# A change to a kernel

A Trainium2 kernel in Tile. Each change is traced through the code before it is run; then its result is given, and at the end why.

## The reference

~~~python
import math
import jax, jax.numpy as jnp
from jax import lax
import numpy as np
D_MODEL = 1024
BATCH = 1
SEQ = 2048
DEPTH = 1
HEAD_DIM = 128
HEADS_PER_GROUP = 4
DILATED_GROUPS = ((128, 1), (512, 4), (2048, 16))
N_GROUPS = 3
N_ATTN_HEADS = N_GROUPS * HEADS_PER_GROUP
QKV_WIDTH = N_ATTN_HEADS * HEAD_DIM
ATTN_WIDTH = HEADS_PER_GROUP * HEAD_DIM
CONV_WIDTH = D_MODEL
CONV_K = 3
N_BUCKETS = 32
MAX_EXACT = 16
MAX_DISTANCE = 2048
BLOCK = 128
DEEPNORM_ALPHA = (2.0 * DEPTH) ** 0.25
DEEPNORM_BETA = (8.0 * DEPTH) ** -0.25
LN_EPS = 1e-5
NEG_INF = -1e30
COL_WIDTHS = (QKV_WIDTH, QKV_WIDTH, QKV_WIDTH, ATTN_WIDTH,
              CONV_WIDTH, CONV_WIDTH, CONV_WIDTH, CONV_WIDTH,
              D_MODEL, D_MODEL)
IN_COLS = 4 * QKV_WIDTH // 4 * 3 // 3 * 1 * 3 + ATTN_WIDTH + 4 * CONV_WIDTH + 2 * D_MODEL
kernel_name = "hybrid_dilated_attn_shortconv_gated_merge"
def _split_cols(proj):
    offsets = []
    acc = 0
    for w in COL_WIDTHS[:-1]:
        acc += w
        offsets.append(acc)
    return jnp.split(proj, offsets, axis=-1)
def _t5_bucket(dist):
    n = jnp.maximum(dist, 1).astype(jnp.float32)
    large = MAX_EXACT + (jnp.log(n / MAX_EXACT) / math.log(MAX_DISTANCE / MAX_EXACT)
                         * (N_BUCKETS - MAX_EXACT)).astype(jnp.int32)
    large = jnp.minimum(large, N_BUCKETS - 1)
    return jnp.where(dist < MAX_EXACT, dist, large)
def _dilated_group_attention(q, k, v, bias_tab, window, dilation):
    bsz, seq, n_h, e = q.shape
    sub_len = seq // dilation
    n_blk = -(-sub_len // BLOCK)
    sub_pad = n_blk * BLOCK
    n_steps = window // dilation
    def to_sub(t):
        t = t.reshape(bsz, sub_len, dilation, n_h, e).transpose(0, 2, 3, 1, 4)
        return jnp.pad(t, ((0, 0), (0, 0), (0, 0), (0, sub_pad - sub_len), (0, 0)))
    def band(t):
        t = jnp.pad(t, ((0, 0), (0, 0), (0, 0), (BLOCK, 0), (0, 0)))
        t = t.reshape(bsz, dilation, n_h, n_blk + 1, BLOCK, e)
        return jnp.concatenate([t[:, :, :, :-1], t[:, :, :, 1:]], axis=4)
    qb = to_sub(q).reshape(bsz, dilation, n_h, n_blk, BLOCK, e)
    kb = band(to_sub(k))
    vb = band(to_sub(v))
    a_idx = jnp.arange(BLOCK)[:, None]
    b_idx = jnp.arange(2 * BLOCK)[None, :]
    steps = a_idx + BLOCK - b_idx
    key_sub = jnp.arange(n_blk)[:, None, None] * BLOCK - BLOCK + b_idx[None]
    valid = ((steps >= 0) & (steps <= n_steps))[None] & (key_sub >= 0)
    bucket = _t5_bucket(jnp.maximum(steps, 0) * dilation)
    bias = bias_tab[bucket].transpose(2, 0, 1).astype(jnp.float32)
    s = jnp.einsum('bdhnqe,bdhnke->bdhnqk', qb, kb).astype(jnp.float32) * (HEAD_DIM ** -0.5)
    s = s + bias[None, None, :, None]
    s = jnp.where(valid[None, None, None], s, NEG_INF)
    lse = jax.nn.logsumexp(s, axis=-1)
    p = jnp.exp(s - lse[..., None]).astype(v.dtype)
    o = jnp.einsum('bdhnqk,bdhnke->bdhnqe', p, vb)
    o = o.reshape(bsz, dilation, n_h, sub_pad, e)[:, :, :, :sub_len]
    lse = lse.reshape(bsz, dilation, n_h, sub_pad)[..., :sub_len]
    o = o.transpose(0, 3, 1, 2, 4).reshape(bsz, seq, n_h, e)
    lse = lse.transpose(0, 3, 1, 2).reshape(bsz, seq, n_h)
    return o, lse
def _layer_norm(x, g, b):
    xf = x.astype(jnp.float32)
    mu = jnp.mean(xf, axis=-1, keepdims=True)
    var = jnp.mean(jnp.square(xf - mu), axis=-1, keepdims=True)
    return ((xf - mu) * lax.rsqrt(var + LN_EPS) * g + b).astype(x.dtype)
def setup_inputs(seed: int = 0) -> dict:
    key = jax.random.key(seed)
    ks = jax.random.split(key, 14)
    f32 = jnp.float32
    x = jax.random.normal(ks[0], (BATCH, SEQ, D_MODEL), f32)
    c = jax.random.normal(ks[1], (BATCH, D_MODEL), f32)
    w_ada = jax.random.normal(ks[2], (DEPTH, D_MODEL, 3 * D_MODEL), f32) * (0.1 * D_MODEL ** -0.5)
    b_ada = jax.random.normal(ks[3], (DEPTH, 3 * D_MODEL), f32) * 0.01
    n_cols = sum(COL_WIDTHS)
    col_scale = np.ones((n_cols,), np.float32)
    col_scale[2 * QKV_WIDTH:3 * QKV_WIDTH] = DEEPNORM_BETA
    w_in = jax.random.normal(ks[4], (DEPTH, D_MODEL, n_cols), f32) * (D_MODEL ** -0.5) * jnp.asarray(col_scale)
    conv_w = jax.random.normal(ks[5], (DEPTH, CONV_K, CONV_WIDTH), f32) * (CONV_K ** -0.5)
    conv_b = jax.random.normal(ks[6], (DEPTH, CONV_WIDTH), f32) * 0.01
    rel_bias = jax.random.normal(ks[7], (N_BUCKETS, N_ATTN_HEADS), f32) * 0.5
    w_attn_out = jax.random.normal(ks[8], (DEPTH, ATTN_WIDTH, D_MODEL), f32) * (ATTN_WIDTH ** -0.5) * DEEPNORM_BETA
    w_conv_out = jax.random.normal(ks[9], (DEPTH, CONV_WIDTH, D_MODEL), f32) * (CONV_WIDTH ** -0.5) * DEEPNORM_BETA
    w_o = jax.random.normal(ks[10], (DEPTH, D_MODEL, D_MODEL), f32) * (D_MODEL ** -0.5) * DEEPNORM_BETA
    ln_g = 1.0 + jax.random.normal(ks[11], (DEPTH, D_MODEL), f32) * 0.01
    ln_b = jax.random.normal(ks[12], (DEPTH, D_MODEL), f32) * 0.01
    return {"x": x, "c": c, "w_ada": w_ada, "b_ada": b_ada, "w_in": w_in,
            "conv_w": conv_w, "conv_b": conv_b, "rel_bias": rel_bias,
            "w_attn_out": w_attn_out, "w_conv_out": w_conv_out, "w_o": w_o,
            "ln_g": ln_g, "ln_b": ln_b}
def reference(x, c, w_ada, b_ada, w_in, conv_w, conv_b, rel_bias,
              w_attn_out, w_conv_out, w_o, ln_g, ln_b):
    bsz, seq, _ = x.shape
    for layer in range(DEPTH):
        mod = jax.nn.silu(c) @ w_ada[layer] + b_ada[layer]
        shift, scale, gate = jnp.split(mod, 3, axis=-1)
        h = x * (1.0 + scale[:, None]) + shift[:, None]
        proj = h @ w_in[layer]
        q, k, v, g_attn, u, b_gate, c_gate, g_conv, m_attn, m_conv = _split_cols(proj)
        q = q.reshape(bsz, seq, N_ATTN_HEADS, HEAD_DIM)
        k = k.reshape(bsz, seq, N_ATTN_HEADS, HEAD_DIM)
        v = v.reshape(bsz, seq, N_ATTN_HEADS, HEAD_DIM)
        outs, lses = [], []
        for gi, (window, dilation) in enumerate(DILATED_GROUPS):
            hs = slice(gi * HEADS_PER_GROUP, (gi + 1) * HEADS_PER_GROUP)
            o_g, lse_g = _dilated_group_attention(q[:, :, hs], k[:, :, hs], v[:, :, hs],
                                                  rel_bias[:, hs], window, dilation)
            outs.append(o_g)
            lses.append(lse_g)
        o_all = jnp.stack(outs, axis=0)
        wts = jax.nn.softmax(jnp.stack(lses, axis=0), axis=0)
        o = jnp.sum(wts[..., None].astype(o_all.dtype) * o_all, axis=0).reshape(bsz, seq, ATTN_WIDTH)
        a_out = (o * jax.nn.silu(g_attn)) @ w_attn_out[layer]
        z = c_gate * u
        zp = jnp.pad(z, ((0, 0), (CONV_K - 1, 0), (0, 0)))
        cw = conv_w[layer]
        y_conv = (cw[0] * zp[:, :-2] + cw[1] * zp[:, 1:-1] + cw[2] * zp[:, 2:]) + conv_b[layer]
        s_out = (b_gate * y_conv * jax.nn.silu(g_conv)) @ w_conv_out[layer]
        merged = jax.nn.sigmoid(m_attn) * a_out + jax.nn.sigmoid(m_conv) * s_out
        y = merged @ w_o[layer]
        x = _layer_norm(DEEPNORM_ALPHA * x + (1.0 + gate[:, None]) * y, ln_g[layer], ln_b[layer])
    return x
_drawn_inputs = setup_inputs
def setup_inputs(seed=0):
    import zlib
    import numpy as np
    out = dict(_drawn_inputs(seed))
    spreads = {}
    factors = {'c': 3.084,
     'w_ada': 3.014,
     'b_ada': 8.0,
     'conv_b': 27.478,
     'rel_bias': 8.0,
     'w_attn_out': 7.581,
     'ln_g': 32.143,
     'ln_b': 32.633}
    for name, (base, spread) in spreads.items():
        noise = np.random.default_rng([zlib.crc32(name.encode()), seed]).standard_normal(out[name].shape)
        drawn = base * np.exp(spread * noise) if base else spread * noise
        out[name] = __import__('jax').numpy.asarray(drawn.astype(out[name].dtype))
    for name, factor in factors.items():
        out[name] = (out[name] * factor).astype(out[name].dtype)
    return out
~~~

## The kernel

This version passes the check below. Parts that the changes do not touch are left out, as marked.

~~~python
import math
from contextlib import ExitStack, contextmanager
import numpy as np
import concourse.bass as bass
import concourse.tile as tile
from concourse import mybir
from concourse.masks import make_identity
from concourse._compat import with_exitstack
F32 = mybir.dt.float32
F32R = mybir.dt.float32r
AF = mybir.ActivationFunctionType
ALU = mybir.AluOpType
AX = mybir.AxisListType
P = 128
DM = 1024
SEQ = 2048
KT = DM // P
CH = 512
NCH = SEQ // CH
NH = 4
DILATIONS = (1, 4, 16)
N_BUCKETS = 32
MAX_EXACT = 16
MAX_DISTANCE = 2048
QSCALE = 128.0 ** -0.5
ALPHA = 2.0 ** 0.25
# ... lines 27 to 32 stand in the diff
    y = np.arange(LAG)
    u = 255 - y
    ok = (u >= 0) & (u <= 128)
    for g, dil in enumerate(DILATIONS):
        dist = np.maximum(u, 0) * dil
        n = np.maximum(dist, 1).astype(np.float32)
        large = MAX_EXACT + (np.log(n / np.float32(MAX_EXACT)) / np.float32(math.log(MAX_DISTANCE / MAX_EXACT))
                             * np.float32(N_BUCKETS - MAX_EXACT)).astype(np.int32)
        b = np.where(dist < MAX_EXACT, dist, np.minimum(large, N_BUCKETS - 1))
        oh[b[ok], g, y[ok]] = -1.0
# ... lines 43 to 49 stand in the diff
        return psum1.tile([P, CH], F32, tag=tag, bufs=bufs, name=tag)
    def load_raw(src):
        raw = wp.tile([P, DM], F32, name="raw", bufs=2)
        SP.dma_start(raw, src)
        return raw
    def split_unit(raw):
        hi = wp.tile([P, DM], F32R, name="whi", bufs=4)
        lo = wp.tile([P, DM], F32R, name="wlo", bufs=4)
        split(hi, lo, raw)
        return hi, lo
    def parts_of(xs, store):
        hi = hp.tile([P, CH], F32R, name="hhi", bufs=13)
        lo = hp.tile([P, CH], F32R, name="hlo", bufs=13)
        split(hi, lo, xs)
        store.append((hi, lo))
    def prep(src, store):
        def pre():
            for k in range(KT):
                xs = hp.tile([P, CH], F32, name="xs", bufs=3)
                SP.dma_start(xs, src[:, k, :])
                V.tensor_scalar(xs, xs, scp[:, k:k + 1], mod[:, 0, k:k + 1], op0=ALU.mult, op1=ALU.add)
                parts_of(xs, store)
        return pre
    def prep_rows(srcs, store):
        def pre():
            for src in srcs:
                xs = hp.tile([P, CH], F32, name="xs", bufs=3)
                SP.dma_start(xs, src)
                parts_of(xs, store)
        return pre
    segs = []
    later = {}
    def seg(srcs, fn, pre=None):
        segs.append([srcs, fn, pre])
    def after(i, fn):
        later.setdefault(i, []).append(fn)
    def run_segs():
        raws, units = {}, {}
        n_raw = n_unit = 0
        for i in range(len(segs)):
            while n_raw < min(i + 5, len(segs)):
                raws[n_raw] = [load_raw(s) for s in segs[n_raw][0]]
                n_raw += 1
                while n_unit < min(i + 3, n_raw):
                    if segs[n_unit][2] is not None:
                        segs[n_unit][2]()
                    units[n_unit] = [split_unit(r) for r in raws.pop(n_unit)]
                    n_unit += 1
            while n_unit < min(i + 3, len(segs)):
                if segs[n_unit][2] is not None:
                    segs[n_unit][2]()
                units[n_unit] = [split_unit(r) for r in raws.pop(n_unit)]
                n_unit += 1
            segs[i][1](i, *units.pop(i))
            for f in later.pop(i, []):
                f()
        while later:
            for f in later.pop(min(later)):
                f()
        segs.clear()
    def gemm(unit, rhs, base=0):
        ps = bank("mm", 3)
        for k, xk in enumerate(rhs):
            sl = slice((base + k) * P, (base + k + 1) * P)
            pass3(ps, [t[:, sl] for t in unit], xk, k == 0, k == len(rhs) - 1)
        return ps
    def pass3(o, a, b, start, stop):
        PE.matmul(o, a[0], b[0], start=start, stop=False)
        PE.matmul(o, a[0], b[1], start=False, stop=False)
        PE.matmul(o, a[1], b[0], start=False, stop=stop)
    def classes(t):
# ... lines 121 to 131 stand in the diff
        kr = kq.tile([P, P + CH], F32, name="kr", bufs=1)
        SP.dma_start(qr, qk_scr[g * NH + j, :, c * CH:(c + 1) * CH])
        SP.dma_start(kr[:, P - n0:], qk_scr[12 + g * NH + j, :, c * CH - n0:(c + 1) * CH])
        qh = kq.tile([P, CH], F32R, name="qh", bufs=2)
        kh = kq.tile([P, P + CH], F32R, name="kh", bufs=2)
        if g == 2:
            q, k = qh.bitcast(F32), kh[:, P:].bitcast(F32)
            S.activation(classes(q), classes_of(qr), AF.Copy, scale=-QSCALE)
            S.copy(classes(k), classes_of(kr[:, P:]))
            box["qk"] = q, k
            return
        ql = kq.tile([P, CH], F32R, name="ql", bufs=2)
        kl = kq.tile([P, P + CH], F32R, name="kl", bufs=2)
        S.activation(qh, qr, AF.Copy, scale=-QSCALE)
        V.scalar_tensor_tensor(ql, qr, -QSCALE, qh.bitcast(F32), op0=ALU.mult, op1=ALU.subtract)
        split(kh[:, P - n0:], kl[:, P - n0:], kr[:, P - n0:])
        box["qk"] = (qh, ql), (kh, kl)
    def attention(i, g, j, c, box, v, voff, vprev, st, done):
        P_t, keys, PT = [None] * 4, [None] * 4, {}
        vs = slice(voff, voff + P)
        def qk():
            q, k = box["qk"]
            for b0 in (0, 2):
                ps = bank("s", 2)
                rows = []
                for b in (b0, b0 + 1):
                    o = ps[:, (b - b0) * 256:(b - b0 + 1) * 256]
                    qs = slice(b * P, (b + 1) * P)
                    keys[b] = (b - 1, b)
                    w, src = slice(0, 256), slice(0, 256)
                    if g == 2:
                        keys[b] = (b,)
                        w, src = slice(P, 256), slice(0, P)
                        PE.matmul(o[:, src], q[:, qs], k[:, qs], start=True, stop=True)
                    else:
                        first = b == 0 and (g == 1 or c == 0)
                        ks = slice(b * P, (b + 2) * P)
                        if first:
                            keys[b] = (b,)
                            w, src = slice(P, 256), slice(0, P)
                            ks = slice(P, 3 * P)
                        pass3(o, [t[:, qs] for t in q], [t[:, ks] for t in k], True, True)
                    rows.append((b, w, o[:, src]))
                for b, w, sc in rows:
                    pt = pa.tile([P, 256], F32, name="p", bufs=8)
                    P_t[b] = pt
                    bias = nb[g][j][:, w] if g < 2 else nb[g][j]
                    col = j * 4 + b
                    V.tensor_tensor_reduce(pt[:, w], sc, bias, 1.0, 3e38, ALU.add, ALU.min,
                                           accum_out=st[:, 0, col:col + 1])
                    S.activation(pt[:, w], pt[:, w], AF.Exp, scale=-1.0, bias=st[:, 0, col:col + 1],
                                 accum_out=st[:, 1, col:col + 1])
# ... lines 184 to 189 left out
        def whole(name, ps, sl, bufs):
            t = pa.tile([P, CH], F32, name=name, bufs=bufs)
# ... lines 192 to 194 left out
        def parts(ps, n):
            hi = pa.tile([P, CH], F32R, name="pth", bufs=2)
            lo = pa.tile([P, CH], F32R, name="ptl", bufs=2)
            split(hi[:, :n], lo[:, :n], ps[:, :n])
            return hi, lo
        def tr():
            if g == 2:
                t = whole("ptf", transposed([(b, b) for b in range(4)]), slice(0, CH), 1)
# ... lines 203 to 211 left out
            t = whole("ptf", ps, slice(256, 384 + len(edge) * P), 1)
            PT[3] = t[:, :P]
            PT[-1] = t[:, P:256] if edge else None
        def pv():
# ... lines 216 to 220 left out
            else:
                for kb in (0, 2, 1):
                    pass3(ps[:, kb * P:(kb + 2) * P], [t[:, kb, vs] for t in v[:2]], PT[kb], kb == 0, False)
                if PT[-1] is not None:
# ... lines 225 to 227 left out
        after(i, qk)
        after(i + 1, tr)
        after(i + 2, pv)
    def heads_of(g, c, h, h_block, vprev, st, done):
        vts = []
        for pair in range(2):
            va = pa.tile([P, 3, 256], F32R, name="va", bufs=3)
            vb = pa.tile([P, 3, 256], F32R, name="vb", bufs=3) if g < 2 else None
            v3 = pa.tile([P, 256], F32, name=f"v3{pair}", bufs=2)
            vts.append((va, vb, v3))
            box = {}
            def vseg(i, *units, b0, box=box, va=va, vb=vb, v3=v3):
                if units:
                    box["u"] = units
                ps = bank("mm", 3)
                for b in (b0, b0 + 1):
                    o = ps[:, (b - b0) * 256:(b - b0 + 1) * 256]
                    for k in range(KT):
                        hi, lo = box["u"][k // 4]
                        sl = slice((k % 4) * 256, (k % 4 + 1) * 256)
                        pass3(o, [h_block(t, b) for t in h[k]], (hi[:, sl], lo[:, sl]), k == 0, k == KT - 1)
# ... lines 249 to 251 left out
                if g == 2:
                    S.copy(dst.bitcast(F32), src)
                else:
                    split(dst, vb[:, b0:b0 + n].rearrange("p b k -> p (b k)"), src)
                if n == 1:
                    S.copy(v3, ps[:, 256:])
            for b0 in (0, 2):
                i = len(segs)
                seg([w_v[g, pair, 0], w_v[g, pair, 1]] if b0 == 0 else [],
                    lambda i, *units, b0=b0, vseg=vseg: vseg(i, *units, b0=b0))
            for n in range(2):
                j, at = 2 * pair + n, i + 1 + n
                qk_box = {}
                after(at - 2, lambda j=j, qk_box=qk_box: load_qk(g, j, c, qk_box))
# ... lines 266 to 296 stand in the diff
        rows = pm.tile([32, P], F32, name="rows", bufs=2)
        V.tensor_copy(rows, ps[:32, :P])
        write(rows)
    def pre_all(first, src, h, g):
        make = prep(src, h)
        def pre():
            if g is not None:
                load_nb(g)
            make()
        segs[first][2] = pre
    for c in range(NCH):
        h = []
        first = len(segs)
        for g in (1, 2):
            st = kq.tile([P, 2, 16], F32, name="st", bufs=3)
            def done(j, ps, g=g, c=c, st=st):
                ot = pm.tile([P, CH], F32, name=f"o0{j % 2}")
# ... lines 314 to 317 left out
                SP.dma_start(o_scr[g - 1, j, :, c].rearrange("b p n -> p b n"),
                             ot.rearrange("p (b n) -> p b n", b=4))
                if j < NH - 1:
                    return
                def write(rows):
                    for s in range(2):
                        for jj in range(NH):
                            r = rows[s * 16 + jj * 4:s * 16 + jj * 4 + 4, :]
                            if g == 1:
                                SP.dma_start(st_scr[0, :, jj, :, s, c, :],
                                             r.rearrange("b (k n) -> b k n", k=4))
                            else:
                                for b in range(4):
                                    SP.dma_start(
                                        st_scr[1, b, jj, :, s, c, :].rearrange("k (r a) -> r k a", r=4),
# ... lines 333 to 342 left out
    for c in range(NCH):
        h = []
        first = len(segs)
        st = kq.tile([P, 2, 16], F32, name="st", bufs=3)
        o0, box = [None] * NH, {}
        def done(j, ps, c=c, st=st, o0=o0, box=box):
            o0[j] = pm.tile([P, CH], F32, name=f"o0{j}")
            V.tensor_copy(o0[j], ps)
            if j < NH - 1:
                return
            def write(rows):
                for s in range(2):
                    SP.dma_start(st0_scr[c, s], rows[s * 16:(s + 1) * 16, :])
            stats_out(st, write)
# ... lines 357 to 363 stand in the diff
                        V.tensor_copy(al[:, s, g, :].rearrange("j (n c) -> j c n", c=4),
                                      raw[:, s, :].rearrange("j (c n) -> j c n", c=4))
                    else:
                        V.tensor_copy(al[:, s, g, :].rearrange("j (a r c) -> j c r a", r=4, c=4),
                                      raw[:, s, :].rearrange("j (c r a) -> j c r a", r=4, c=4))
            nm = pm.tile([NH * 4, P], F32, name="nm")
# ... lines 370 to 373 left out
            S.activation(al[:, 0], al[:, 0], AF.Exp)
# ... lines 375 to 380 left out
            SP.dma_start(al_scr[c].rearrange("g j n -> j g n"), al[:, 0])
        def merge(j, c=c, o0=o0):
            alpha = []
            for g in range(3):
                ab = pm.tile([P, CH], F32, name="ab", bufs=3)
                t = al_scr[c, g, j * 4]
                SP.dma_start(ab, bass.AP(tensor=t.tensor, offset=t.offset, ap=[[0, P], [1, CH]]))
                alpha.append(ab)
            ab = alpha[0]
            V.tensor_mul(o0[j], o0[j], ab)
            for g in (1, 2):
                og = pm.tile([P, 4, P], F32, name="og", bufs=2)
                SP.dma_start(og, o_scr[g - 1, j, c].rearrange("c p n -> p c n"))
                av = alpha[g].rearrange("p (n c) -> p c n", c=4)
                V.tensor_mul(av, av, og)
                V.tensor_add(o0[j], o0[j], alpha[g])
            gt = pm.tile([P, CH], F32, name="gt", bufs=1)
# ... lines 398 to 413 stand in the diff
def layer_kernel(ctx: ExitStack, tc: tile.TileContext, x, xm, xn, cvec, wada, bada, w_main, w_v,
                 convw, convb, relb, onehot, w_ao, w_co, w_o, ln_g, ln_b, out):
    nc = tc.nc
    V, S, G, PE, SP = nc.vector, nc.scalar, nc.gpsimd, nc.tensor, nc.sync
    PAIR = 2 * CH
    dram = ctx.enter_context(tc.tile_pool(name="dram", bufs=1, space=bass.MemoryType.DRAM))
    const = ctx.enter_context(tc.tile_pool(name="const", bufs=1))
# ... lines 421 to 424 left out
    mod = const.tile([P, 3, KT], F32, name="mod")
    badat = const.tile([P, 3, KT], F32, name="badat")
    scp = const.tile([P, KT], F32, name="scp")
    cw = const.tile([P, KT, 4], F32, name="cw")
    powe = const.tile([P, 1], F32, name="powe")
    halo = const.tile([P, KT, 2], F32, name="halo")
    gate_acc = const.tile([P, 4], F32, name="gate_acc")
    lagd = dram.tile([3, NH, LAG], F32, name="lagd")
    nb_scr = dram.tile([3, NH, P, 256], F32, name="nb_scr")
    qk_scr = dram.tile([24, P, SEQ], F32, name="qk_scr")
    ga_scr = dram.tile([NH, P, SEQ], F32, name="ga_scr")
    o_scr = dram.tile([2, NH, NCH, NCH, P, P], F32, name="o_scr")
    st_scr = dram.tile([2, NCH, NH, 4, 2, NCH, 32], F32, name="st_scr")
    st0_scr = dram.tile([NCH, 2, NH * 4, P], F32, name="st0_scr")
    al_scr = dram.tile([NCH, 3, NH * 4, P], F32, name="al_scr")
# ... lines 440 to 480 stand in the diff
        b11, b12, b21, b22 = xa[:, :CH], xa[:, CH:PAIR], xb[:, :CH], xb[:, CH:PAIR]
        t1, t2, t4 = half(), half(), half()
        t_split(T, 1, i, b11)
        t_split(T, 2, i, b21)
        V.tensor_sub(t1, b12, b11)
        V.tensor_sub(t2, b22, t1)
# ... lines 487 to 493 left out
    def s_split(w, src, tag, bufs):
        n = src.shape[1]
        hi = w.tile([P, n], F32R, name=tag + "h", bufs=bufs)
        lo = w.tile([P, n], F32R, name=tag + "l", bufs=bufs)
        split(hi, lo, src)
        return hi, lo
    def stationary_parts(w, raw1, raw2, n):
        S_ = {}
        def put(p, pair, at):
            S_[p] = tuple(t[:, at * n:(at + 1) * n] for t in pair)
# ... lines 504 to 518 left out
        s4 = half()[:, :n]
# ... lines 520 to 529 left out
    def keep(bank):
        r = half()
        S.copy(r, bank)
# ... lines 533 to 555 left out
    def products_by_row(S_, T, rows, c11, c12, c21, c22):
# ... lines 557 to 562 left out
        r2, r3 = half(), half()
# ... lines 564 to 570 left out
    def flush(n=0):
        while len(todo) > n:
            todo.pop(0)()
    def load_parts(w, src1, src2, n):
        raws = []
        for src in ((src1, src2) if src2 is not None else (src1,)):
            raw = raw_tile()
            SP.dma_start(raw, src)
            raws.append(raw)
        if src2 is None:
            raws = [raws[0][:, :2 * n], raws[0][:, 2 * n:]]
        return stationary_parts(w, raws[0], raws[1], n)
    def step(w, src1, src2, n, uses, pre=None, how=None):
        S_ = load_parts(w, src1, src2, n)
        flush()
        if pre is not None:
            pre()
        for T, rows, consumer in uses:
            todo.append(lambda T=T, rows=rows, consumer=consumer: (how or products)(S_, T, rows, *consumer()))
    def sum_to(dst):
        return lambda r, bank: V.tensor_add(dst, r, bank)
    def t_rows(T, loads):
        def pre():
            for i, load in loads:
                xa, xb = big(), big()
# ... lines 596 to 598 left out
    def silu_c(cb, sg):
        SP.dma_start(cb, bcast_row(cvec, DM))
        S.activation(sg, cb, AF.Sigmoid)
        V.tensor_mul(cb, cb, sg)
    def dot_v(wt, cb, junk, acc):
        for q in range(4):
            sl = slice(q * 256, (q + 1) * 256)
            V.tensor_tensor_reduce(junk, wt[:, sl], cb[:, sl], 1.0, 0.0, ALU.mult, ALU.add,
                                   accum_out=acc[:, q:q + 1])
    def dot_g(wt, cb, acc):
        G.tensor_mul(wt, wt, cb)
        for q in range(4):
            sl = slice(q * 256, (q + 1) * 256)
            S.activation(wt[:, sl], wt[:, sl], AF.Copy, accum_out=acc[:, q:q + 1])
    def dot_end(m, k, acc):
        V.tensor_reduce(mod[:, m, k:k + 1], acc, axis=AX.X, op=ALU.add)
        V.tensor_add(mod[:, m, k:k + 1], mod[:, m, k:k + 1], badat[:, m, k:k + 1])
    def load_h(p, i):
        def load(xa, xb):
            for t, k in ((xa, i), (xb, i + 4)):
                for cc in range(2):
                    SP.dma_start(t[:, cc * CH:(cc + 1) * CH], xn[2 * p + cc, :, k, :])
                S.activation(t[:, :PAIR], t[:, :PAIR], AF.Identity, scale=scp[:, k:k + 1],
                             bias=mod[:, 0, k:k + 1])
        return load
    def bias_rows():
        rb, flip = const.tile([N_BUCKETS + 1, 3 * NH], F32, name="rb"), row()[:, :P]
        V.memset(rb, 1.0)
        SP.dma_start(rb[:N_BUCKETS], relb)
        for g in range(3):
            oh, lg = half(), half()
            SP.dma_start(oh[:N_BUCKETS + 1, :LAG], onehot[:, g])
            pl = ps_bank()
            PE.matmul(pl[:NH, :LAG], rb[:, g * NH:(g + 1) * NH], oh[:N_BUCKETS + 1, :LAG], start=True, stop=True)
            S.copy(lg[:NH, :LAG], pl[:NH, :LAG])
            SP.dma_start(lagd[g], lg[:NH, :LAG])
# ... lines 635 to 638 left out
    def bias_tiles(g, flip):
        w, hks = 256 if g < 2 else P, []
        for j0 in range(0, NH, 2):
            hk = half()
            hks.append(hk)
# ... lines 644 to 646 left out
                             bass.AP(tensor=t.tensor, offset=t.offset + 256 - w, ap=[[1, P], [1, w]]))
        def tiles():
            for j0, hk in zip(range(0, NH, 2), hks):
                r, pf = half(), ps_bank()
                for j in range(2):
                    PE.matmul(pf[:, j * 256:j * 256 + w], flip, hk[:, j * 256:j * 256 + w], start=True, stop=True)
                for j in range(2):
# ... lines 654 to 660 stand in the diff
        cb = row()
        with tc.tile_pool(name="ada", bufs=1, reuse_waits="tile") as ada:
            silu_c(cb, big()[:, :DM])
            SP.dma_start(badat, bada)
            def first_h(i):
                def load(xa, xb):
                    for t, k in ((xa, i), (xb, i + 4)):
                        ws = []
                        for m in (1, 0):
                            wt = ada.tile([P, DM], F32, name="wt", bufs=5)
                            SP.dma_start(wt, wada[m, k])
                            ws.append(wt)
# ... lines 673 to 677 left out
                            dot_g(ws[1], cb, acc[:, 1])
                        dot_end(1, k, acc[:, 0])
                        V.tensor_scalar_add(scp[:, k:k + 1], mod[:, 1, k:k + 1], 1.0)
                        dot_end(0, k, acc[:, 1])
                    load_h(0, i)(xa, xb)
                return load
            S0 = load_parts(w, w_main[W_Q + NH], w_main[W_Q + NH + 1], CH)
# ... lines 685 to 690 stand in the diff
        SP.dma_start(cw[:, :, 3], convb)
        def gate_part(k):
            if k == 0:
                cbox.append(row())
                silu_c(cbox[0], big()[:, :DM])
            wt = raw_tile()
            SP.dma_start(wt, wada[2, k])
            dot_v(wt, cbox[0], half()[:, :256], gate_acc)
# ... lines 699 to 701 left out
        for p in range(2):
# ... lines 703 to 706 left out
            order = [u + g * NH + j for g in (1, 2, 0) for u in (W_Q, W_K) for j in (0, 2)]
            for u in order:
                def heads(u=u, p=p):
                    local = u % (3 * NH) < NH
                    m = [big()[:, :PAIR] for _ in range(2)]
                    def put(k, at):
                        def f(r, bank):
                            if local:
                                V.tensor_add(m[k][:, at * CH:(at + 1) * CH], r, bank)
                            else:
                                V.tensor_add(m[k].rearrange("q (c n a) -> q c n a", c=4, n=2)[:, :, at],
                                             r.rearrange("q (a c) -> q c a", c=4),
                                             bank.rearrange("q (a c) -> q c a", c=4))
                            if (k, at) not in ((0, 1), (1, 0)):
                                return
                            if local:
                                SP.dma_start(qk_scr[u + k, :, p * PAIR:(p + 1) * PAIR], m[k])
                            else:
                                SP.dma_start(qk_scr[u + k].rearrange("q (c s a) -> q c s a", c=4, s=2)[:, :, p],
# ... lines 726 to 729 left out
                if p == 0 and u == W_Q + NH:
                    todo.append(lambda heads=heads, T=T: products_by_row(S0, T, range(4), *heads()))
# ... lines 732 to 734 left out
                if p == 0 and u == W_K + 2 * NH:
                    flips.append(bias_rows())
                if p == 0 and u in (W_Q, W_Q + 2, W_K):
                    todo.append(bias_tiles((W_Q, W_Q + 2, W_K).index(u), flips[0]))
            for j in range(0, NH, 2):
                def silus(j=j, p=p):
                    m = [big()[:, :PAIR] for _ in range(2)]
                    def put(k, at):
                        def f(r, bank):
                            s, o = half(), m[k][:, at:at + CH]
                            V.tensor_add(o, r, bank)
                            S.activation(s, o, AF.Sigmoid)
                            V.tensor_mul(o, o, s)
                            if (k, at) in ((0, CH), (1, 0)):
                                SP.dma_start(ga_scr[j + k, :, p * PAIR:(p + 1) * PAIR], m[k])
# ... lines 750 to 752 left out
            for n in range(KT):
                box = {}
                def conv(box=box, n=n):
                    z = box["z"] = big()
                    V.tensor_copy(z[:, 0:2], halo[:, n, :])
                    def zmul(at):
                        def f(r, bank):
                            t = half()
                            V.tensor_add(t, r, bank)
                            V.tensor_mul(z[:, 2 + at:2 + at + CH], t, z[:, 2 + at:2 + at + CH])
                        return f
                    def u1(r, bank):
                        V.tensor_add(z[:, 2 + CH:2 + PAIR], r, bank)
                        V.tensor_mul(z[:, 2 + CH:2 + PAIR], z[:, 2 + CH:2 + PAIR], box["c1"])
                        V.tensor_copy(halo[:, n, :], z[:, PAIR:PAIR + 2])
                        y = box["y"] = big()[:, :PAIR]
                        S.activation(y, z[:, 0:PAIR], AF.Identity, scale=cw[:, n, 0:1], bias=cw[:, n, 3:4])
                        V.scalar_tensor_tensor(y, z[:, 1:PAIR + 1], cw[:, n, 1:2], y, op0=ALU.mult, op1=ALU.add)
                        V.scalar_tensor_tensor(y, z[:, 2:PAIR + 2], cw[:, n, 2:3], y, op0=ALU.mult, op1=ALU.add)
                    def c1(r, bank):
                        box["c1"] = half()
                        V.tensor_add(box["c1"], r, bank)
                    return sum_to(z[:, 2:2 + CH]), u1, zmul(0), c1
                def gates(box=box, n=n, p=p):
                    g = big()[:, :PAIR]
                    y = box["y"]
                    def g1(r, bank):
                        V.tensor_add(g[:, CH:], r, bank)
                        V.tensor_mul(y, y, g)
                        S.activation(g, g, AF.Sigmoid)
                        V.tensor_mul(y, y, g)
                        V.tensor_mul(y, y, box["b"])
                        SP.dma_start(y_scr[p, n], y)
                    def bs(at):
                        def f(r, bank):
                            V.tensor_add(box["b"][:, at:at + CH], r, bank)
                        return f
                    box["b"] = big()[:, :PAIR]
# ... lines 791 to 793 left out
            for d in range(KT):
                def mixes(p=p, d=d):
                    m = [big()[:, :PAIR] for _ in range(2)]
                    def out_(k):
                        S.activation(m[k], m[k], AF.Sigmoid)
                        SP.dma_start(sg_scr[p, k, d], m[k])
# ... lines 800 to 804 left out
                        out_(1)
                    if p == 0:
                        gate_part(d)
                    return sum_to(m[0][:, :CH]), c12, c21, sum_to(m[1][:, CH:])
                step(w, w_main[W_MA + d], w_main[W_MC + d], CH, [(T, range(4), mixes)])
        flush()
    with ExitStack() as stage:
# ... lines 812 to 821 stand in the diff
            if i == 0:
                gate_row = rows_["gate"] = row()
                for hh in range(2):
                    pg = ps_bank()
# ... lines 826 to 832 stand in the diff
                V.tensor_mul(t[:, :DM], t[:, :DM], rows_["gate"])
            if i == 3:
                for name, src in (("g", ln_g), ("b", ln_b)):
                    rows_[name] = row()
                    SP.dma_start(rows_[name], bcast_row(src, DM))
        return load
    pre = t_rows(T, [(i, load_w(i)) for i in range(4)])
# ... lines 840 to 861 stand in the diff
                    V.tensor_mul(z, z, rows_["g"])
                    G.tensor_add(z, z, rows_["b"])
                    SP.dma_start(out[rows, :], z)
                return f
            return put(0, 0, False), put(0, 1, True), put(1, 0, True), put(1, 1, False)
        step(w, mg_scr[tb].rearrange("q k t -> q (k t)"), mg_scr[tb + 1].rearrange("q k t -> q (k t)"),
             CH, [(T, range(4), norm)], pre, products_by_row if tb == 0 else None)
        pre = None
    flush()
def kernel(x, c, w_ada, b_ada, w_in, conv_w, conv_b, rel_bias, w_attn_out, w_conv_out, w_o, ln_g, ln_b):
# ... lines 872 to 876 left out
    aw = NH * P
# ... lines 878 to 882 left out
    cols += [3 * qkv + aw + i * DM for i in range(7)]
    q, k, v = (win[:, cols[i]:cols[i + 1]] for i in range(3))
    g_attn = win[:, cols[3]:cols[4]]
    u, bg, cg, gc, ma, mc = (win[:, cols[i]:cols[i] + DM] for i in range(4, 10))
    w_main = np.concatenate([stationary(w) for w in (q, k, g_attn, u, bg, cg, gc, ma, mc)])
    w_v = v.reshape(2, 4, P, 3, 2, 256).transpose(3, 4, 0, 2, 1, 5).reshape(3, 2, 2, P, DM)
    ao = stationary(np.asarray(w_attn_out)[0])
    ao = ao.reshape(4, 2, P, aw).transpose(0, 2, 1, 3).reshape(4, P, 2 * aw)
    wo = np.asarray(w_o)[0].reshape(4, 2, P, 2, CH).transpose(3, 0, 2, 1, 4).reshape(2, 4, P, 2 * CH)
    ins = {
        "x": x0,
        "xm": x0.reshape(CH, NCH, KT, P).transpose(1, 3, 2, 0),
        "xn": x0.reshape(NCH, CH, KT, P).transpose(0, 3, 2, 1),
        "cvec": np.asarray(c).reshape(1, DM),
        "wada": np.asarray(w_ada)[0].T.reshape(3, KT, P, DM),
        "bada": np.asarray(b_ada)[0].reshape(3, KT, P).transpose(2, 0, 1),
        "w_main": w_main,
        "w_v": w_v,
        "convw": np.asarray(conv_w)[0].reshape(3, KT, P).transpose(1, 2, 0),
        "convb": np.asarray(conv_b)[0].reshape(KT, P).T,
        "relb": np.asarray(rel_bias),
        "onehot": bucket_rows(),
        "w_ao": ao,
        "w_co": stationary(np.asarray(w_conv_out)[0]),
        "w_o": wo,
        "ln_g": np.asarray(ln_g).reshape(1, DM),
        "ln_b": np.asarray(ln_b).reshape(1, DM),
# ... lines 910 to 912 left out
    args = [nc.dram_tensor(n, t.shape, mybir.dt.from_np(t.dtype), kind="ExternalInput").ap()
            for n, t in ins.items()]
    args.append(nc.dram_tensor("out_y", (SEQ, DM), F32, kind="ExternalOutput").ap())
# ... lines 916 to 918 left out
    return r.results[0]["out_y"].reshape(1, SEQ, DM)
~~~

## The check

Each version is built for the chip and then run in the instruction-level simulator with its race detector on. The run must end, and the outputs must be finite and agree with the reference within bounds. A version can fail by a data race, a semaphore race, a deadlock, NaN or inf, wrong values, a read of memory that it has not written, or a refusal by the build. The simulator fills memory that was never written with NaN and refuses most reads of bytes that still belong to an earlier tile. Tile gives a tile its slot at its first write; tiles of one tag take their slots in the order in which the code first writes them, while other ready work may be reordered; a deadlock over slots is found when the kernel is built. The race detector takes semaphore waits and drains, with what follows from them, as order. Queue order serves between TensorE's matmuls and transposes, except in the row-tile case below; on another engine it does not order a compute instruction's write after an earlier compute instruction's read, whatever the distance. It also counts as data races, when nothing orders them, two engines on one PSUM bank and 32-partition quadrant, reads included; two matmuls from different row tiles of one tiling mode into one bank and quadrant; and two Pool instructions in which different Q7 cores both read or both write the same 16 partitions, the cores being counted from each operand's start partition. A wait on an engine's compute instruction covers its earlier compute instructions. Most reads of SBUF or PSUM bytes last written under another tensor's name are refused, padding included.

## Change 1, to the kernel above

~~~diff
--- before.py
+++ after.py
@@ -27,6 +27,7 @@
 LN_EPS = 1e-5
 MASKED = 1e30
 LAG = 384
+LATE = 3
 W_Q, W_K, W_G, W_U, W_B, W_C, W_GC, W_MA, W_MC = 0, 12, 24, 28, 36, 44, 52, 60, 68
 def bucket_rows():
     oh = np.zeros((N_BUCKETS + 1, 3, LAG), np.float32)
@@ -43,7 +44,7 @@
         oh[N_BUCKETS, g, ~ok] = MASKED
     return oh
 def attention_stage(tc, psum1, wp, hp, kq, pa, pm, split, ident, scp, mod, w_v, w_ao, w_co, xm, xn,
-                    qk_scr, nb_scr, ga_scr, o_scr, st_scr, st0_scr, al_scr, om_scr, y_scr, sg_scr, pa_scr, mg_scr):
+                    qk_scr, nb_scr, ga_scr, o_scr, st_scr, st0_scr, al_scr, om_scr, y_scr, sg_scr, mg_scr):
     nc = tc.nc
     V, S, G, PE, SP = nc.vector, nc.scalar, nc.gpsimd, nc.tensor, nc.sync
     def bank(tag, bufs):
@@ -121,11 +122,12 @@
         return t.rearrange("p (r a) -> p r a", r=4)
     def classes_of(t):
         return t.rearrange("p (a r) -> p r a", r=4)
-    nb = [[kq.tile([P, P if g == 2 else 256], F32, name=f"nb{g % 2}{j}" if g < 2 else f"nb{g}{j}")
-           for j in range(NH)] for g in range(3)]
+    nb = [None] * 3
     def load_nb(g):
+        w = P if g == 2 else 256
+        nb[g] = [kq.tile([P, w], F32, name=f"nb{max(g, 1)}{j}") for j in range(NH)]
         for j in range(NH):
-            SP.dma_start(nb[g][j], nb_scr[g, j, :, :256 if g < 2 else P])
+            SP.dma_start(nb[g][j], nb_scr[g, j, :, :w])
     def load_qk(g, j, c, box):
         n0 = P if g == 0 and c > 0 else 0
         qr = kq.tile([P, CH], F32, name="qr", bufs=1)
@@ -266,31 +268,34 @@
                 attention(at, g, j, c, qk_box, vts[pair], n * P, vprev[pair] if vprev else None, st,
                           lambda ps, j=j: done(j, ps))
         return vts
-    def co_segs(c):
-        ys, at = [], slice((c % 2) * CH, (c % 2 + 1) * CH)
+    def out_segs(c):
+        os_, ys, at, box, late = [], [], slice((c % 2) * CH, (c % 2 + 1) * CH), {}, []
         for d in range(KT):
-            def coseg(i, unit, d=d):
-                sg = pm.tile([P, CH], F32, name="sg", bufs=2)
-                SP.dma_start(sg, sg_scr[c // 2, 1, d, :, at])
+            def gate(which, d=d):
+                sg = pm.tile([P, CH], F32, name=f"sg{which}", bufs=LATE + 2 if which else 2)
+                SP.dma_start(sg, sg_scr[c // 2, which, d, :, at])
+                return sg
+            def coseg(i, unit, d=d, gate=gate):
+                sg = box["co", d] = gate(1)
                 V.tensor_mul(sg, sg, gemm(unit, ys))
-                SP.dma_start(pa_scr[c // 2, d, :, at], sg)
-            seg([w_co[d]], coseg, prep_rows([y_scr[c // 2, k, :, at] for k in range(KT)], ys) if d == 0 else None)
-    def ao_segs(c):
-        os_, at, box = [], slice((c % 2) * CH, (c % 2 + 1) * CH), {}
-        for d in range(KT):
-            def aoseg(i, *units, d=d):
+            def aoseg(i, *units, d=d, gate=gate):
                 if units:
                     box["u"] = units[0]
-                sg = pm.tile([P, CH], F32, name="sg", bufs=2)
-                co = pm.tile([P, CH], F32, name="co", bufs=2)
-                SP.dma_start(sg, sg_scr[c // 2, 0, d, :, at])
-                SP.dma_start(co, pa_scr[c // 2, d, :, at])
+                sg = gate(0)
                 V.tensor_mul(sg, sg, gemm(box["u"], os_, base=(d % 2) * NH))
-                V.tensor_add(sg, sg, co)
+                V.tensor_add(sg, sg, box["co", d])
                 SP.dma_start(mg_scr[c * 4:(c + 1) * 4, :, d, :].rearrange("b q t -> q b t"),
                              sg.rearrange("q (b t) -> q b t", t=P))
-            seg([w_ao[d // 2]] if d % 2 == 0 else [], aoseg,
-                prep_rows([om_scr[c, :, j, :] for j in range(NH)], os_) if d == 0 else None)
+            co = lambda d=d, f=coseg: seg([w_co[d]], f, prep_rows(
+                [y_scr[c // 2, k, :, at] for k in range(KT)], ys) if d == 0 else None)
+            ao = lambda d=d, f=aoseg: seg([w_ao[d // 2]] if d % 2 == 0 else [], f, prep_rows(
+                [om_scr[c, :, j, :] for j in range(NH)], os_) if d == 0 else None)
+            co()
+            late.append(ao)
+            if d >= LATE:
+                late.pop(0)()
+        while late:
+            late.pop(0)()
     def stats_out(st, write):
         ps = bank("pt", 2)
         PE.transpose(ps[:32, :P], st.rearrange("p s c -> p (s c)"), ident)
@@ -357,7 +362,7 @@
             al = pm.tile([NH * 4, 2, 3, P], F32, name="al")
             SP.dma_start(al[:, :, 0, :], st0_scr[c].rearrange("s j n -> j s n"))
             for g in (1, 2):
-                raw = pm.tile([NH * 4, 2, P], F32, name="alr", bufs=2)
+                raw = pm.tile([NH * 4, 2, P], F32, name="alr", bufs=1)
                 SP.dma_start(raw, st_scr[g - 1, c].rearrange("j k s c n -> (j k) s (c n)"))
                 for s in range(2):
                     if g == 1:
@@ -398,16 +403,17 @@
             SP.dma_start(gt, ga_scr[j, :, c * CH:(c + 1) * CH])
             V.tensor_mul(o0[j], o0[j], gt)
             SP.dma_start(om_scr[c, :, j, :], o0[j])
+        if c == 0:
+            after(len(segs), lambda: load_nb(0))
         hb = lambda t, b: t[:, b * P:(b + 1) * P]
         v_prev = heads_of(0, c, h, hb, v_prev, st, done)
         for jj in range(NH):
-            after(len(segs) + 3 + jj, lambda jj=jj, merge=merge: merge(jj))
+            after(len(segs) + 3 + jj // 2, lambda jj=jj, merge=merge: merge(jj))
         pre_all(first, xn[c], h, None)
-        co_segs(c)
         if c > 0:
-            ao_segs(c - 1)
-    ao_segs(NCH - 1)
-    for g in (1, 2, 0):
+            out_segs(c - 1)
+    out_segs(NCH - 1)
+    for g in (1, 2):
         load_nb(g)
     run_segs()
 @with_exitstack
@@ -440,41 +446,38 @@
     om_scr = dram.tile([NCH, P, NH, CH], F32, name="om_scr")
     y_scr = dram.tile([2, KT, P, PAIR], F32, name="y_scr")
     sg_scr = dram.tile([2, 2, KT, P, PAIR], F32, name="sg_scr")
-    pa_scr = dram.tile([2, KT, P, PAIR], F32, name="pa_scr")
     mg_scr = dram.tile([SEQ // P, P, KT, P], F32, name="mg_scr")
     def split(hi, lo, src):
         S.copy(hi, src)
         V.tensor_sub(lo, src, hi.bitcast(F32))
     rooms = {}
     @contextmanager
-    def block_products():
+    def block_products(*order):
         with ExitStack() as s:
+            rooms["stack"] = s
             rooms["ps"] = s.enter_context(tc.tile_pool(name="psum2", bufs=1, space=bass.MemoryType.PSUM,
                                                        reuse_waits="tile"))
-            rooms["work"] = s.enter_context(tc.tile_pool(name="work", bufs=1, reuse_waits="tile"))
-            rooms["t"] = s.enter_context(tc.tile_pool(name="tp", bufs=1, reuse_waits="tile"))
-            rooms["s"] = s
-            yield rooms["work"]
-    def t_pool(i):
-        if i < 3:
-            return rooms["t"]
-        if rooms.get("s3") is not rooms["s"]:
-            rooms["s3"] = rooms["s"]
-            rooms["t3"] = rooms["s"].enter_context(tc.tile_pool(name="tp3", bufs=1, reuse_waits="tile"))
-        return rooms["t3"]
+            for what in order:
+                open_room(what)
+            yield rooms["s"]
+    def open_room(what):
+        name = what if isinstance(what, str) else "t" + "".join(map(str, what))
+        pool = rooms["stack"].enter_context(tc.tile_pool(name=name, bufs=1, reuse_waits="tile"))
+        for key in ((what,) if isinstance(what, str) else what):
+            rooms[key] = pool
     def ps_bank():
         return rooms["ps"].tile([P, CH], F32, name="pb", bufs=8)
     def big():
-        return rooms["work"].tile([P, PAIR + 64], F32, name="big", bufs=4)
+        return rooms["prep"].tile([P, PAIR + 64], F32, name="big", bufs=4)
     def row():
-        return rooms["work"].tile([P, DM], F32, name="row", bufs=2)
+        return rooms["prep"].tile([P, DM], F32, name="row", bufs=2)
     def half():
-        return rooms["work"].tile([P, CH], F32, name="t", bufs=7)
+        return rooms["prep"].tile([P, CH], F32, name="t", bufs=7)
     def raw_tile():
-        return rooms["work"].tile([P, DM], F32, name="raw", bufs=3)
+        return rooms["s"].tile([P, DM], F32, name="raw", bufs=3)
     def t_split(T, p, i, src):
-        hi = t_pool(i).tile([P, CH], F32R, name=f"th{p}{i}")
-        lo = t_pool(i).tile([P, CH], F32R, name=f"tl{p}{i}")
+        hi = rooms[i].tile([P, CH], F32R, name=f"th{p}{i}")
+        lo = rooms[i].tile([P, CH], F32R, name=f"tl{p}{i}")
         split(hi, lo, src)
         T[p, i] = (hi, lo)
     def t_row(T, i, xa, xb):
@@ -654,7 +657,7 @@
                     S.copy(r[:, j * 256:j * 256 + w], pf[:, j * 256:j * 256 + w])
                     SP.dma_start(nb_scr[g, j0 + j, :, :w], r[:, j * 256:j * 256 + w])
         return tiles
-    with block_products() as w:
+    with block_products("s", "prep", (0, 1, 2)) as w:
         V.memset(halo, 0.0)
         V.memset(powe, -0.5)
         T = {}
@@ -685,6 +688,7 @@
             t_rows(T, [(i, first_h(i)) for i in range(3)])()
             xa, xb = big(), big()
             first_h(3)(xa, xb)
+        open_room((3,))
         t_row(T, 3, xa, xb)
         for n in range(KT):
             SP.dma_start(cw[:, n, :3], convw[n])
@@ -812,10 +816,10 @@
         psum1 = stage.enter_context(tc.tile_pool(name="psum", bufs=1, space=bass.MemoryType.PSUM,
                                                  reuse_waits="tile"))
         pool = lambda name: stage.enter_context(tc.tile_pool(name=name, bufs=1, reuse_waits="tile"))
-        wp, hp, kq, pa, pm = (pool(n) for n in ("wp", "hp", "kq", "pa", "pm"))
+        wp, hp, pm, kq, pa = (pool(n) for n in ("wp", "hp", "pm", "kq", "pa"))
         attention_stage(tc, psum1, wp, hp, kq, pa, pm, split, ident, scp, mod, w_v, w_ao, w_co, xm, xn,
-                        qk_scr, nb_scr, ga_scr, o_scr, st_scr, st0_scr, al_scr, om_scr, y_scr, sg_scr, pa_scr, mg_scr)
-    w = ctx.enter_context(block_products())
+                        qk_scr, nb_scr, ga_scr, o_scr, st_scr, st0_scr, al_scr, om_scr, y_scr, sg_scr, mg_scr)
+    w = ctx.enter_context(block_products("s", (1, 2, 3), (0,), "prep"))
     T, rows_ = {}, {}
     def load_w(i):
         def load(xa, xb):
@@ -826,7 +830,7 @@
                     for k in range(4):
                         PE.transpose(pg[:, k * P:(k + 1) * P],
                                      mod[:, 2, hh * 4 + k:hh * 4 + k + 1].to_broadcast([P, P]), ident)
-                    S.copy(gate_row[:, hh * CH:(hh + 1) * CH], pg)
+                    S.activation(gate_row[:, hh * CH:(hh + 1) * CH], pg, AF.Copy, scale=1.0 / ALPHA)
             for t, k in ((xa, i), (xb, i + 4)):
                 for hh in range(2):
                     SP.dma_start(t[:, hh * CH:(hh + 1) * CH], w_o[hh, k // 2, :, (k % 2) * CH:(k % 2 + 1) * CH])
@@ -840,22 +844,27 @@
     for tb in range(0, SEQ // P, 2):
         def norm(tb=tb):
             zs = [big()[:, :DM] for _ in range(2)]
+            ss = [w.tile([P, 4], F32, name=f"ss{k}", bufs=2) for k in range(2)]
             def put(k, hh, last):
                 def f(r, bank):
-                    z = zs[k]
+                    z, sums = zs[k], ss[k]
                     hs = slice(hh * CH, (hh + 1) * CH)
                     rows = slice((tb + k) * P, (tb + k + 1) * P)
                     xr = half()
                     SP.dma_start(xr, x[rows, hs])
                     V.tensor_add(z[:, hs], r, bank)
-                    V.scalar_tensor_tensor(z[:, hs], xr, ALPHA, z[:, hs], op0=ALU.mult, op1=ALU.add)
+                    V.tensor_tensor_reduce(z[:, hs], xr, z[:, hs], 1.0, 0.0, ALU.add, ALU.add,
+                                           accum_out=sums[:, hh:hh + 1])
                     if not last:
                         return
                     mv = w.tile([P, 4], F32, name="mv", bufs=2)
-                    o = raw_tile()
-                    S.activation(o, z, AF.Copy, scale=-1.0 / DM, accum_out=mv[:, 0:1])
-                    S.activation(o, z, AF.Square, bias=mv[:, 0:1], accum_out=mv[:, 1:2])
-                    V.tensor_scalar(mv[:, 1:2], mv[:, 1:2], 1.0 / DM, LN_EPS, op0=ALU.mult, op1=ALU.add)
+                    V.tensor_add(mv[:, 0:1], sums[:, 0:1], sums[:, 1:2])
+                    V.tensor_scalar(mv[:, 0:1], mv[:, 0:1], -1.0 / DM, 0.0, op0=ALU.mult, op1=ALU.add)
+                    for h2 in range(2):
+                        S.activation(half(), z[:, h2 * CH:(h2 + 1) * CH], AF.Square, bias=mv[:, 0:1],
+                                     accum_out=sums[:, 2 + h2:3 + h2])
+                    V.tensor_add(mv[:, 1:2], sums[:, 2:3], sums[:, 3:4])
+                    V.tensor_scalar(mv[:, 1:2], mv[:, 1:2], 1.0 / DM, LN_EPS / ALPHA ** 2, op0=ALU.mult, op1=ALU.add)
                     G.tensor_tensor(mv[:, 2:3], mv[:, 1:2], powe, op=ALU.pow)
                     V.tensor_mul(mv[:, 3:4], mv[:, 0:1], mv[:, 2:3])
                     S.activation(z, z, AF.Identity, scale=mv[:, 2:3], bias=mv[:, 3:4])
~~~

### Trace

1. The diff, hunk by hunk.
   - `LATE = 3`; `pa_scr` leaves the signature, the call and the DRAM list.
   - `nb` tiles are made inside `load_nb`, with tags `nb1j` (g 0 and 1 share) and `nb2j`.
   - `out_segs` replaces `co_segs` and `ao_segs`: tags `sg0` (2 bufs) and `sg1` (5), and `box["co", d]` in place of the DRAM round trip.
   - `alr` goes to one buf.
   - `load_nb(0)` is hung on a segment, merges run two per segment, and `out_segs(c - 1)` is the only output work per chunk.
   - `work`/`tp`/`tp3` become pools `s`, `prep` and `t...`; the order of `pm`, `kq`, `pa` changes.
   - The gate row is scaled by `1.0 / ALPHA`; the norm uses `tensor_tensor_reduce`, `ss0`/`ss1` and two half-width `Square`s.

2. Shared `nb1j`: can g = 0 overwrite g = 1's bias while it is needed? Let F be the first segment of g = 0, c = 0. The last g = 1 heads start at G = F-8; their last `qk` is at `at` = G+5 = F-3. `after(len(segs), lambda: load_nb(0))` fires after segment F, so every reader of the old tile is already written and the DMA waits on its release. The first g = 0 `qk` has i = F+1 and `at` = F+2, after the load. `nb[0]` is looked up at run time, so None is never indexed. The widths 256 and P match the reads. The first loop's `pre_all` call is among the left-out lines; the printed one passes None.

3. Segment order in `out_segs`: co0 co1 co2 co3 ao0 co4 ao1 co5 ao2 co6 ao3 co7 ao4 ao5 ao6 ao7. Are closures bound per `d`? `d=d, f=coseg`, `f=aoseg` and `gate=gate` fix each one. `coseg(i, unit)` always has one weight; `aoseg` with odd d takes none and reads `box["u"]`, set by the preceding even ao. Only co segments fall between, and they do not touch "u".

4. `sg1` slots: after co3 four are live (0..3). ao0 consumes tile 0 before co4, so the live count stays at four; after co7 it is 4..7. Five slots suffice, and every wait points to an instruction written earlier. `sg0` is written, summed and stored within one segment.

5. `hhi`/`hlo`, 13 slots. `ys` takes 8 and `os_` 4, now live together: 12. The next chunk's `h` pre is emitted before segment first-2, which is ao6; by then co7 has read `ys`, so the count is 4 + 8 = 12. `out_segs(3)` directly after `out_segs(2)` gives the same 12. The `ys` pre falls before the third head segment with `h` still live: 8 + 8 = 16. Is that a cycle? The sixth `ys` tile waits for `h[0]`, freed by the fourth head segment's matmuls. Those need `whi` tiles already written and an `mm` bank (3), and nothing behind `ys` in this tag. Other ready work may pass the waiting write, so it resolves.

6. `whi`, 4 slots, with the ao weight held across a co. Running co4: ao0, co4, co5 = 3. Running ao1: ao0, co5, ao2 = 3. Running co6: ao2, co6, co7 = 3. Running ao6: ao6 plus two head units = 3. Running h0: 2 + 2 = 4. It fits, and `raw` is split in the same order as loaded.

7. Merge timing. Let L be the length after a chunk's heads. The last `pv` sits at L+3 and is registered by `heads_of` before `merge(0)` and `merge(1)` on the same key, so `done(3)` writes `al_scr` first. Merges 2 and 3 fall on L+4. For c = 0, L = H, the first head of c = 1. ao0 of `out_segs(0)` is H+8 and its pre is emitted before H+6 runs, after both merges, so `om_scr[0]` is written first. At key H+4 chunk 0's merges were registered before chunk 1's `pv(0)`, so `o0[0]` is rewritten only after merge 0 at H+3.

8. Adjacent g = 0 heads: `va` and `vb`, 3 slots. At H the old pair 0 (last `pv` at H+1), old pair 1 (H+3) and new pair 0 are live: 3. New pair 1 comes at H+2, after old pair 0 ends. `v30` and `v31` hold previous and current: 2. `alr` with one buf only serializes g = 1 and g = 2.

9. Space in the attention stage. Change: `sg` +6144, `alr` -1024, `nb` -4096, net +1024 bytes per partition. Printed tiles: wp 40960, hp 59392, kq 29568, pa 40960, pm 40448, sum 211328; printed constants with a 512-byte identity are near 1056. The Trainium skill gives about 208 KiB usable, 212992. That leaves about 600 bytes. The left-out lines may hold further tiles, so the total cannot be finished; this remains the open risk. In the last stage the only growth is four small `ss` tiles.

10. Pools. First stage: `rooms["s"]`, `rooms["prep"]`, `rooms[0..2]`; key 3 opens after `ada` closes and before `t_row(T, 3, ...)`. Last stage: keys 1,2,3, then 0, then `prep`, all before use. `w` is `rooms["s"]`, which `raw_tile`, `mv` and `ss` use. No printed line still uses `t_pool` or `rooms["work"]`.

11. Norm values. With w_o times gate/ALPHA, z = x + y/ALPHA, which is the old z over ALPHA. The variance shrinks by ALPHA², and `LN_EPS / ALPHA ** 2` follows, so the normalized result is the same. `tensor_tensor_reduce(..., 1.0, 0.0, ADD, ADD)` gives the sum of x + z, with all operands in SBUF. Is `sums` complete at the last call? The last flag is on (0,1) and (1,0), the same pair `heads` treats as final in its (0,1)/(1,0) test, and there all of `m[k]` is sent out. Columns 2 and 3 are written by the two `Square`s before the add.

12. The two unread `half()` outputs share 7 slots. Each is written after its sums are ready and freed at once; tiles held by the products are released by consumers that need only one more slot at a time. No cycle shows. `z` is overwritten by Identity after both squares, in tracked order.

13. Weighing: slot counts, merge order and algebra all close. The riskiest new access is g = 0's load into the shared `nb1j` slot, closed by `after(len(segs), ...)` placing it at F, past the last g = 1 reader at F-3. SBUF room is the remaining doubt; a pass is forecast.

Verdict before the run: it passes the check (chance of passing: 80 in 100).

### Result

The version passed the check. It also gave the right result on a Trainium2 chip.

## Why change 1 passed

A near version produced NaN or inf:

~~~text
NonfiniteError: om_scr_80 has 65536 nan elements, 100%
~~~

From that version to this one (the hunks that bear on the fault; 3 others are left out):

~~~diff
--- before.py
+++ after.py
@@ -28,4 +28,5 @@
 MASKED = 1e30
 LAG = 384
+LATE = 3
 W_Q, W_K, W_G, W_U, W_B, W_C, W_GC, W_MA, W_MC = 0, 12, 24, 28, 36, 44, 52, 60, 68
 def bucket_rows():
@@ -283,10 +284,17 @@
                 sg = gate(0)
                 V.tensor_mul(sg, sg, gemm(box["u"], os_, base=(d % 2) * NH))
-                V.tensor_add(sg, sg, box["co"])
+                V.tensor_add(sg, sg, box["co", d])
                 SP.dma_start(mg_scr[c * 4:(c + 1) * 4, :, d, :].rearrange("b q t -> q b t"),
                              sg.rearrange("q (b t) -> q b t", t=P))
-            seg([w_co[d]], coseg, prep_rows([y_scr[c // 2, k, :, at] for k in range(KT)], ys) if d == 0 else None)
-            seg([w_ao[d // 2]] if d % 2 == 0 else [], aoseg,
-                prep_rows([om_scr[c, :, j, :] for j in range(NH)], os_) if d == 0 else None)
+            co = lambda d=d, f=coseg: seg([w_co[d]], f, prep_rows(
+                [y_scr[c // 2, k, :, at] for k in range(KT)], ys) if d == 0 else None)
+            ao = lambda d=d, f=aoseg: seg([w_ao[d // 2]] if d % 2 == 0 else [], f, prep_rows(
+                [om_scr[c, :, j, :] for j in range(NH)], os_) if d == 0 else None)
+            co()
+            late.append(ao)
+            if d >= LATE:
+                late.pop(0)()
+        while late:
+            late.pop(0)()
     def stats_out(st, write):
         ps = bank("pt", 2)
@@ -401,5 +409,5 @@
         v_prev = heads_of(0, c, h, hb, v_prev, st, done)
         for jj in range(NH):
-            after(len(segs) + 3 + jj, lambda jj=jj, merge=merge: merge(jj))
+            after(len(segs) + 3 + jj // 2, lambda jj=jj, merge=merge: merge(jj))
         pre_all(first, xn[c], h, None)
         if c > 0:
~~~

The change could most easily have broken at `om_scr`: `merge` writes it, and the `prep_rows` of the first `aoseg` reads it. `run_segs` calls a segment's pre before it runs the segment two places earlier.

Let H be the first head segment of chunk 1; its heads are H to H+3. `len(segs) + 3 + jj // 2` puts chunk 0's merges after H+3 and H+4. `if d >= LATE` puts four `coseg` segments first, so the first `aoseg` is H+8. Its pre runs at the start of H+6, after all four merges are written.

In the near version each `coseg` was followed at once by its `aoseg`, and merges ran at `len(segs) + 3 + jj`. The first `aoseg` was H+5 and its pre ran at the start of H+3, while the merges came after H+3 to H+6. Each of chunk 0's four loads from `om_scr[c, :, j, :]` was therefore written before its store. The message fits: 65536 is 128 × 512, one such slice, all NaN.

`LATE` alone would not do: the fourth merge would still follow H+6. The rule comes from the code's order and the checker's NaN fill: a dependency follows the order in which accesses are written.

The trace in hindsight. The forecast was right. Step 7 decided it: "its pre is emitted before H+6 runs, after both merges". Recounted: the last `pv` is at L+3, the merges at L+3 and L+4, the first `aoseg` at H+8; all hold. Step 13 nevertheless ranked the shared `nb1j` load as riskiest, though the near run failed at `om_scr`. Step 5's "which is ao6" leaves out chunk 1, whose `h` is prepared before chunk 0's third head segment, again with 16 tiles against 13 slots. The sums of step 9 also recount: 211328 bytes printed, about 600 spare. Its open space doubt rested on left-out tiles, and the pass settles that the kernel fits. Step 5 has 16 tiles against 13 slots and relies on reordering; the pass settles that no deadlock arises. Step 12 rested on left-out product code, and the pass settles it likewise.

To carry over. When a change interleaves segments whose preparation is emitted ahead, count the segment at which each DRAM load is written and compare it with the segment after which the matching store is written.
